# A change to a kernel

A Trainium2 kernel in raw Bass. Each change is traced through the code before it is run; then its result is given, and at the end why.

## The inputs

From the reference program:

~~~python
D_MODEL = 1024
BATCH = 1
SEQ = 256
DEPTH = 2
HEAD_DIM = 64
N_Q_HEADS = 8
N_KV_HEADS = 2
GQA_GROUP = N_Q_HEADS // N_KV_HEADS
ATTN_WIDTH = N_Q_HEADS * HEAD_DIM
KV_WIDTH = N_KV_HEADS * HEAD_DIM
WINDOW = 128
BLOCK = 128
CONV_WIDTH = D_MODEL - ATTN_WIDTH
CONV_KERNEL = 31
IN_PROJ_WIDTH = ATTN_WIDTH + 2 * KV_WIDTH + 2 * CONV_WIDTH
D_FF_DENSE = 2816
N_EXPERTS = 8
TOP_K = 2
D_FF_EXPERT = 3584
N_DENSE = (DEPTH + 1) // 2
N_MOE = DEPTH // 2
NORM_EPS = 1e-6
kernel_name = "hybrid_swa_sink_conformer_moe"
_drawn_inputs = setup_inputs
def setup_inputs(seed: int = 0) -> dict:
    key = jax.random.key(seed)
    ks = jax.random.split(key, 24)
    f32 = jnp.float32
    nrm = lambda k, shape, scale: jax.random.normal(k, shape, f32) * scale
    return {
        "x": nrm(ks[0], (BATCH, SEQ, D_MODEL), 1.0),
        "attn_norm_g": 1.0 + nrm(ks[1], (DEPTH, D_MODEL), 0.02),
        "w_in": nrm(ks[2], (DEPTH, D_MODEL, IN_PROJ_WIDTH), D_MODEL ** -0.5),
        "q_norm_g": 1.0 + nrm(ks[3], (DEPTH, HEAD_DIM), 0.02),
        "k_norm_g": 1.0 + nrm(ks[4], (DEPTH, HEAD_DIM), 0.02),
        "sinks": nrm(ks[5], (DEPTH, N_Q_HEADS), 0.5),
        "conv_w": nrm(ks[6], (DEPTH, CONV_KERNEL, CONV_WIDTH), CONV_KERNEL ** -0.5),
        "conv_b": nrm(ks[7], (DEPTH, CONV_WIDTH), 0.02),
        "conv_ln_g": 1.0 + nrm(ks[8], (DEPTH, CONV_WIDTH), 0.02),
        "conv_ln_b": nrm(ks[9], (DEPTH, CONV_WIDTH), 0.02),
        "w_out": nrm(ks[10], (DEPTH, D_MODEL, D_MODEL), D_MODEL ** -0.5),
        "ffn_norm_g": 1.0 + nrm(ks[11], (DEPTH, D_MODEL), 0.02),
        "dense_w_gate": nrm(ks[12], (N_DENSE, D_MODEL, D_FF_DENSE), D_MODEL ** -0.5),
        "dense_w_up": nrm(ks[13], (N_DENSE, D_MODEL, D_FF_DENSE), D_MODEL ** -0.5),
        "dense_w_down": nrm(ks[14], (N_DENSE, D_FF_DENSE, D_MODEL), D_FF_DENSE ** -0.5),
        "w_router": nrm(ks[15], (N_MOE, D_MODEL, N_EXPERTS), D_MODEL ** -0.5),
        "moe_w_gate": nrm(ks[16], (N_MOE, N_EXPERTS, D_MODEL, D_FF_EXPERT), D_MODEL ** -0.5),
        "moe_w_up": nrm(ks[17], (N_MOE, N_EXPERTS, D_MODEL, D_FF_EXPERT), D_MODEL ** -0.5),
        "moe_w_down": nrm(ks[18], (N_MOE, N_EXPERTS, D_FF_EXPERT, D_MODEL), D_FF_EXPERT ** -0.5),
    }
def setup_inputs(seed=0):
    import zlib
    import numpy as np
    out = dict(_drawn_inputs(seed))
    spreads = {}
    factors = {'q_norm_g': 3.058, 'k_norm_g': 5.324, 'sinks': 2.879}
    for name, (base, spread) in spreads.items():
        noise = np.random.default_rng([zlib.crc32(name.encode()), seed]).standard_normal(out[name].shape)
        drawn = base * np.exp(spread * noise) if base else spread * noise
        out[name] = __import__('jax').numpy.asarray(drawn.astype(out[name].dtype))
    for name, factor in factors.items():
        out[name] = (out[name] * factor).astype(out[name].dtype)
    return out
~~~

## The kernel

This version passes the check below. Parts that the changes do not touch are left out, as marked.

~~~python
from contextlib import ExitStack
import concourse.bass as bass
from concourse import mybir
F32 = mybir.dt.float32
F32R = mybir.dt.float32r
I32 = mybir.dt.int32
ALU = mybir.AluOpType
ACT = mybir.ActivationFunctionType
AX = mybir.AxisListType
P = 128
WINDOW = 128
RAW_RING = 6
# ... lines 13 to 15 left out
def hybrid_trunk(nc, x, attn_norm_g, w_in, q_norm_g, k_norm_g, sinks, conv_w, conv_b, conv_ln_g,
                 conv_ln_b, w_out, ffn_norm_g, dense_w_gate, dense_w_up, dense_w_down,
                 w_router, moe_w_gate, moe_w_up, moe_w_down, out):
    _, S, D = x.shape
    L, _, IN_W = w_in.shape
    HD = q_norm_g.shape[1]
    NH = sinks.shape[1]
    TAPS, CW = conv_w.shape[1], conv_w.shape[2]
    AW = NH * HD
    KVW = (IN_W - AW - 2 * CW) // 2
# ... lines 26 to 28 left out
    NB = S // P
    KC = D // P
# ... lines 31 to 38 stand in the diff
    EG = EFF // 512
    S_FRONT = [0, FRONT_SLOTS + 3 * DG]
    S_DENSE = FRONT_SLOTS
    S_MOE = S_FRONT[1] + FRONT_SLOTS
# ... lines 43 to 47 left out
    with ExitStack() as ctx:
        def sb(name, shape, dt=F32):
            return ctx.enter_context(nc.sbuf_tensor(name, shape, dt))
        def sem(name):
            return ctx.enter_context(nc.semaphore(name))
        raw = sb("raw", [P, RAW_RING, SLOT])
# ... lines 54 to 76 stand in the diff
        ss = sb("ss", [P, 4, NB])
# ... lines 78 to 84 left out
        wr = sb("wr", [P, KC, NE])
# ... lines 86 to 109 left out
        ps = ctx.enter_context(nc.psum_tensor("ps", [P, 8, 512], F32))
# ... lines 111 to 118 stand in the diff
        q_n = h_flat[:, 0:NB * AW].rearrange("p (b n) -> p b n", b=NB)
        q_sq = h_flat[:, D:D + NB * AW].rearrange("p (b n) -> p b n", b=NB)
        ln_sq = sig
        ln_sd = h_flat[:, D:D + S]
        ln_r = h_flat[:, D + S:D + 2 * S]
        k_sq = work_a[:, 0:NB * KVW].rearrange("p (b n) -> p b n", b=NB)
# ... lines 125 to 133 stand in the diff
        onehot = work_b[:, 0:NB * NE * P].rearrange("p (b e c) -> p b e c", b=NB, e=NE)
        hT_plain = work_a[:, 0:KC * S].rearrange("p (k t) -> p k t", k=KC)
# ... lines 136 to 148 stand in the diff
        w_high_done = sem("w_high_done")
        w_low_done = sem("w_low_done")
        w_used = sem("w_used")
        pool_consts = sem("pool_consts")
        dve_consts = sem("dve_consts")
        prm_turned = sem("prm_turned")
        prm_ready = sem("prm_ready")
# ... lines 156 to 158 left out
        h_done = sem("h_done")
        h_turned = sem("h_turned")
        hT_high_done = sem("hT_high_done")
# ... lines 162 to 170 stand in the diff
        qk_rms_done = sem("qk_rms_done")
        qk_step = sem("qk_step")
        qk_turned = sem("qk_turned")
        qkT_done = sem("qkT_done")
        scored = sem("scored")
        biased = sem("biased")
# ... lines 177 to 184 left out
        cat_high_done = sem("cat_high_done")
        cat_low_done = sem("cat_low_done")
        ln_sum = sem("ln_sum")
        ln_step = sem("ln_step")
        ln_sq_done = sem("ln_sq_done")
        ln_sd_done = sem("ln_sd_done")
        silu_c = sem("silu_c")
        x_added = sem("x_added")
# ... lines 193 to 213 left out
        zeros_stored = sem("zeros_stored")
# ... lines 215 to 218 left out
        w_in_v = w_in.rearrange("l (k p) n -> l p k n", p=P)
# ... lines 220 to 223 left out
        eg_v = moe_w_gate.rearrange("o e (k p) f -> (o e) p k f", p=P)
        eu_v = moe_w_up.rearrange("o e (k p) f -> (o e) p k f", p=P)
# ... lines 226 to 228 left out
        VAL, GATE = AW + 2 * KVW, AW + 2 * KVW + CW
# ... lines 230 to 240 left out
        def head_place(h):
            return h % 2 * (NH // 2) + h // 2
# ... lines 243 to 248 left out
        def _(sp):
            def load(s, src, k, i=None, per=0):
                if s >= RAW_RING:
                    sp.wait_ge(w_low_done, at(i, per, s - RAW_RING + 1))
                if i is not None:
                    sp.sem_inc(slot_claimed, 1)
# ... lines 255 to 275 stand in the diff
                for j in range(2):
                    load(s + j, ed_v[e, :, 4 * g + 2 * j:4 * g + 2 * j + 2, :], 2, i, per)
            def expert_steps(s, experts, following, i, per):
                groups = [(e, g) for e in experts for g in range(EG)]
                for n, (e, g) in enumerate(groups):
                    after = groups[n + 1] if n + 1 < len(groups) else following
                    if after is not None:
                        gate_up(s + 6 * n, *after, i, per)
                    down(s + 6 * n + (4 if after is not None else 0), e, g, i, per)
# ... lines 285 to 304 stand in the diff
                    dense_down(S_DENSE + 4 + 3 * u, i * 4 + 2 * u, i)
            dense_down(S_DENSE + 3 * DG - 1, 2 * (DG - 1))
# ... lines 307 to 313 stand in the diff
            with sp.Fori(0, NE // 2 - 1) as i:
                expert_steps(S_MOE + 4, (i * 2, i * 2 + 1), (i * 2 + 2, 0), i, PAIR)
            expert_steps(S_MOE + 4 + (NE // 2 - 1) * PAIR, (NE - 2, NE - 1), None, None, 0)
            overflow_passes(sp, passes_in_all(sp), one_pass)
            for t in range(NB):
                sp.wait_ge(combined, 2 * t + 2)
                sp.dma_start(out_v[:, t, :], xr[:, t, :]).then_inc(out_stored, 16)
            sp.wait_ge(out_stored, 16 * NB)
        @block.gpsimd
        def _(pool):
# ... lines 324 to 343 left out
                               pattern=[[-1, 2 * P]], channel_multiplier=1).then_inc(pool_consts, 1)
# ... lines 345 to 358 stand in the diff
            pool.memset(cacc[:, :, :], 0.0).then_inc(pool_consts, 1)
            pool.wait_ge(pool_consts, 13)
            for m in range(MAX_OVER):
                pool.dma_start(y_dram[(NE + m) * P:(NE + m + 1) * P, :], cacc[:, :, :].rearrange("p c t -> p (c t)")).then_inc(zeros_stored, 16)
            pool.wait_ge(zeros_stored, 16 * MAX_OVER)
# ... lines 364 to 382 left out
        def _(act):
            def high(s, i=None, per=0):
                act.wait_ge(landed[s % RAW_RING], at(i, per // RAW_RING * 16, 16 * (s // RAW_RING + 1)))
                if s >= PART_RING:
                    act.wait_ge(w_used, at(i, per, s - PART_RING + 1))
                act.activation(w_part[0][:, s % PART_RING, :], raw[:, s % RAW_RING, :], ACT.Copy).then_inc(w_high_done, 1)
            def norm(q, slots, split=True):
                for b in range(NB):
# ... lines 391 to 394 left out
                    act.activation(h_td[:, b, :], xr[:, b, :], ACT.Square, accum_out=ss[:, q, b:b + 1]).then_inc(sq_done, 1)
                    act.wait_ge(sq_done, 2 * q + b + 1)
                    act.activation(rms[:, q, b:b + 1], ss[:, q, b:b + 1], ACT.Sqrt, scale=1.0 / D, bias=eps_t[:, :]).then_inc(rms_done, 1)
                for j in range(KC // 2):
# ... lines 399 to 401 left out
                    src = ps[:, j, :].rearrange("p (k t) -> p k t", k=2)
                    if split:
# ... lines 404 to 422 stand in the diff
                    norm(0, (0, 1))
                    high(2)
# ... lines 425 to 491 stand in the diff
                load_table(ACT.Sqrt)
            def gather_high(i, per, e):
                for j in range(2):
                    act.wait_ge(gathered, at(i, 2 * per, 2 * e + j + 1))
                    act.activation(xg[0][:, 4 * j:4 * j + 4, e % 2, :], ps[:, (3, 6)[j], :].rearrange("p (k c) -> p k c", k=4), ACT.Copy).then_inc(xg_high_done, 1)
# ... lines 497 to 571 left out
        def _(dve):
# ... lines 573 to 577 left out
            def low(s, i=None, per=0):
                dve.wait_ge(w_high_done, at(i, per, s + 1))
                r, q = s % RAW_RING, s % PART_RING
                dve.tensor_tensor(w_part[1][:, q, :], raw[:, r, :], w_part[0][:, q, :], ALU.subtract).then_inc(w_low_done, 1)
            def norm(q, slots, split=True):
                if q > 0:
                    for b in range(NB):
                        if b == 0:
# ... lines 586 to 592 stand in the diff
                    dve.wait_ge(gain_loaded[q % 2], 16 * (q // 2 + 1))
                    dve.scalar_tensor_tensor(out=h_td[:, b, :], in0=xr[:, b, :], scalar=rstd[:, q, b:b + 1],
                                             in1=gnorm[:, q % 2, :], op0=ALU.mult, op1=ALU.mult).then_inc(h_done, 1)
                if split:
                    for j in range(KC // 2):
# ... lines 598 to 600 left out
                        dve.tensor_tensor(hT[1][:, 2 * j:2 * j + 2, :], ps[:, j, :].rearrange("p (k t) -> p k t", k=2),
                                          hT[0][:, 2 * j:2 * j + 2, :], ALU.subtract).then_inc(hT_low_done, 1)
# ... lines 603 to 630 stand in the diff
                dve.tensor_scalar(mx[:, t, :], mx[:, t, :], -1.0, None, ALU.mult).then_inc(max_done, 1)
            def normalise(l, t):
# ... lines 633 to 635 left out
                dve.tensor_tensor(scores[t][:, :, 0:n], scores[t][:, :, 0:n],
                                  pinv[:, t, :].unsqueeze(2).to_broadcast([P, NH, n]), ALU.mult).then_inc(probs_done, 1)
            def front(l):
                b = S_FRONT[l]
                if l == 0:
                    norm(0, (0, 1))
# ... lines 642 to 665 stand in the diff
                link(dve.reciprocal(qkr[:, :], qkr[:, :]))
                kr = qkr[:, NB * NH:].rearrange("p (b g) -> p b g", b=NB).unsqueeze(3).to_broadcast([P, NB, NKV, HD])
                k_ps = ps[:, 2, :].rearrange("p (b m d) -> p b m d", b=NB, d=HD)[:, :, 0:NKV, :]
                for r in range(2):
                    dve.tensor_tensor(kdup[:, :, :, r, :], k_ps, kr, ALU.mult).then_inc(qk_ready, 1)
# ... lines 671 to 694 stand in the diff
                low(b + 10)
                for c in range(0, CC, 2):
                    dve.wait_ge(cat_high_done, 4 * l + 3 + c // 2)
                    dve.tensor_tensor(cat[1][:, CC + c:CC + c + 2, :], cacc[:, c:c + 2, :], cat[0][:, CC + c:CC + c + 2, :], ALU.subtract).then_inc(cat_low_done, 1)
# ... lines 699 to 751 left out
            def expert_steps(s, n, e, experts, following, i, pers):
                per_s, per_n, per_e = pers
                for k in range(experts * EG):
# ... lines 755 to 767 left out
                    dve.wait_ge(w_used, at(i, per_s, t + 4))
                    dve.wait_ge(silu_done, at(i, per_n, DG + n + k + 2))
                    dve.tensor_tensor(prod_t, ps[:, 1, :], silu_t, ALU.mult).then_inc(prod_done, 1)
                    low(t + 6, i, per_s)
                    low(t + 7, i, per_s)
            dve.memset(eps_t[:, :], EPS).then_inc(dve_consts, 1)
# ... lines 774 to 780 stand in the diff
            norm(1, (b + 1, b + 2))
            low(b + 3)
            dve.wait_ge(w_used, b + 2)
            dve.wait_ge(silu_done, 1)
            dve.tensor_tensor(prod_t, ps[:, 1, :], silu_t, ALU.mult).then_inc(prod_done, 1)
            dve.wait_ge(act_high_done, 1)
            dve.tensor_tensor(act_part[1][:, 0, :], prod_t, act_part[0][:, 0, :], ALU.subtract).then_inc(act_low_done, 1)
# ... lines 788 to 842 left out
        def _(pe):
            def mm(out_, lhsT, rhs, start, stop=False):
                return pe.matmul(out_, lhsT, rhs, start=start, stop=stop, skip_group_check=True)
            def terms(out_, tokens, tidx, weights, widx, start, stop, weights_move=True):
                for n, (a, w) in enumerate(TERMS):
                    x_ = tokens[a][tidx]
                    w_ = weights[w][widx]
                    lhsT, rhs = (x_, w_) if weights_move else (w_, x_)
                    last = mm(out_, lhsT, rhs, start and n == 0, stop and n == 2)
                return last
            def slot(s, k, i=None, per=0):
                pe.wait_ge(w_low_done, at(i, per, s + 1))
                return [part_slot(0, s, k), part_slot(1, s, k)]
            def order(last_slot):
                return [(0, 0), (0, 1), (1, 0), (1, 1)] if last_slot else [(0, 0), (1, 0), (0, 1), (1, 1)]
            def norm_turn(q):
                for b in range(NB):
                    pe.wait_ge(h_done, 2 * q + b + 1)
                    for k in range(KC):
                        last = pe.transpose(ps[:, k // 2, (k % 2) * S + b * P:(k % 2) * S + (b + 1) * P],
                                            h_td[:, b, k * P:(k + 1) * P], ident[:, :])
                        if b == 1 and k % 2:
                            last.then_inc(h_turned, 1)
# ... lines 866 to 959 stand in the diff
                project(2)
# ... lines 961 to 987 left out
            def gate_up(s, r, i, per):
                for m in range(2):
                    for j in range(2):
                        w = slot(s + 2 * m + j, 4, i, per)
                        for k in range(4):
                            last = terms(ps[:, m, :], xg, (slice(None), 4 * j + k, r, slice(None)), w, (slice(None), k, slice(None)),
                                         j == 0 and k == 0, j == 1 and k == 3)
                        last.then_inc(w_used, 1)
# ... lines 996 to 1096 left out
~~~

## The check

Each version is built for the chip and then run in the instruction-level simulator with its race detector on. The run must end, and the outputs must be finite and agree with the reference within bounds. A version can fail by a data race, a semaphore race, a deadlock, NaN or inf, wrong values, a read of memory that it has not written, or a refusal by the build. The simulator fills memory that was never written with NaN and refuses most reads of bytes that still belong to an earlier tile.

## Change 1, to the kernel above

~~~diff
--- before.py
+++ after.py
@@ -31,8 +31,13 @@
     CC = CW // P
     HP = NH // 2
     PAD = TAPS - 1
+    QUAD = 32
+    TG = (TAPS + 3) // 4
+    CG = CW // QUAD
+    REP = S + 4 * (TG - 1)
+    OUT_BANK = (0, 6)
+    T1_BANK = (0, 1, 6, 7)
     EPS = 1e-6
-    NPRM = TAPS + 3
     assert NB == 2 and KC == 8 and CC == 4 and HD == 64 and NKV == 2 and NH == 8 and L == 2
     FRONT_SLOTS = 11
     DG = DFF // 256
@@ -54,23 +59,25 @@
         w_part = [sb("w_high", [P, PART_RING, SLOT], F32R), sb("w_low", [P, PART_RING, SLOT], F32R)]
         xr = sb("xr", [P, NB, D])
         h_td = sb("h_td", [P, NB, D])
-        hT = [sb("hT_high", [P, KC, S], F32R), sb("hT_low", [P, KC, S], F32R)]
+        hT_both = sb("hT_both", [P, CG * REP], F32R)
         cat = [sb("cat_high", [P, KC, S], F32R), sb("cat_low", [P, KC, S], F32R)]
         act_part = [sb("act_high", [P, 2, 512], F32R), sb("act_low", [P, 2, 512], F32R)]
         gnorm = sb("gnorm", [P, 2, D])
-        hpad = sb("hpad", [P, CC, PAD + S])
+        hpad = sb("hpad", [P, CC, PAD + S + 2])
         cacc = sb("cacc", [P, CC, S])
         v_sb = sb("v_sb", [P, NB, KVW])
         sc0 = sb("sc0", [P, NH, P + 1])
         work_a = sb("work_a", [P, 3072])
         work_b = sb("work_b", [P, NH * (2 * P + 1)])
-        warm = sb("warm", [P, 2])
+        warm = sb("warm", [P, 16])
         ndist = sb("ndist", [P, 2 * P])
         ident = sb("ident", [P, P])
         ones = sb("ones", [P, P])
         mean_w = sb("mean_w", [P, P])
         tri = sb("tri", [P, P])
-        pcol = sb("pcol", [P, L, CC, NPRM])
+        pcol = sb("pcol", [P, 3, L, CC])
+        taps = sb("taps", [P, L, TG, CC, 4])
+        mask = sb("mask", [P, QUAD])
         qkg = sb("qkg", [P, 2, L])
         sink_b = sb("sink_b", [P, L, NH])
         eps_t = sb("eps_t", [P, 1])
@@ -111,8 +118,8 @@
         MAX_OVER = (2 * S) // (P + 1)
         y_dram = nc.dram_tensor("y_slots", ((NE + MAX_OVER) * P, D), F32, kind="Internal").ap()
         zero_r = sb("zero_r", [P, P], F32R)
-        CONST_LOADS = 16 * 11
-        DVE_CONSTS = 5
+        CONST_LOADS = 16 * (3 + 4)
+        DVE_CONSTS = 7
         GATHER_AT = 3
         h_flat = h_td[:, :, :].rearrange("p b d -> p (b d)")
         sig = h_flat[:, 0:CC * S].rearrange("p (c t) -> p c t", c=CC)
@@ -125,9 +132,12 @@
         kdup = work_a[:, 512:1024].rearrange("p (b g r d) -> p b g r d", b=NB, g=NKV, r=2)
         kT = work_a[:, 1024:1536].rearrange("p (g t) -> p g t", g=NKV)
         qT = work_a[:, 2048:3072].rearrange("p (j t) -> p j t", j=HP)
-        prm = work_b[0:NPRM, 0:L * CW].rearrange("n (l c) -> n l c", l=L)
-        head_rows = work_b[0:2 * L, L * CW:L * CW + 2 * HD]
-        HEAD_COLS = L * CC * NPRM
+        hT = [hT_both[:, n * KC * S:(n + 1) * KC * S].rearrange("p (k t) -> p k t", k=KC) for n in range(2)]
+        hrep = hT_both[:, :].bitcast(F32).rearrange("p (c g s) -> p c g s", c=CC, g=4)
+        tap_rows = work_b[:, 0:L * P].rearrange("n (l m) -> n l m", l=L)
+        VEC = 3 * L * CC
+        vec_rows = work_b[0:VEC + 2 * L, L * P:(L + 1) * P]
+        wconv = gnorm[:, :, :].rearrange("p h (i g m) -> p h i g m", i=TG, g=4)
         pT = work_a[:, :].rearrange("p (m h q) -> p m h q", m=3, h=NH)
         sc1 = work_b[:, :].rearrange("p (h s) -> p h s", h=NH)
         scores = [sc0[:, :, :], sc1]
@@ -136,13 +146,14 @@
         y_sb = work_a[:, 0:D]
         silu_t = work_a[:, 2048:2560]
         prod_t = work_a[:, 2560:3072]
-        xg = [t[:, :, :].rearrange("p k (r c) -> p k r c", r=2) for t in hT]
+        xg = [t.rearrange("p k (r c) -> p k r c", r=2) for t in hT]
         y_rows = raw[:, 0:4, 0:D]
-        products = [gnorm[:, m // 2, m % 2 * 2 * S:(m % 2 + 1) * 2 * S].rearrange("p (c t) -> p c t", c=2) for m in range(4)]
         x_loaded = [sem("x_loaded0"), sem("x_loaded1")]
         block0_projected = sem("block0_projected")
         ident_ready = sem("ident_ready")
         consts_loaded = sem("consts_loaded")
+        taps_loaded = sem("taps_loaded")
+        sinks_loaded = sem("sinks_loaded")
         gain_loaded = [sem("gain_loaded0"), sem("gain_loaded1")]
         landed = [sem(f"landed{i}") for i in range(RAW_RING)]
         slot_claimed = sem("slot_claimed")
@@ -162,9 +173,10 @@
         hT_low_done = sem("hT_low_done")
         sig_done = sem("sig_done")
         glu_done = sem("glu_done")
-        conv_dve = sem("conv_dve")
-        conv_pool = sem("conv_pool")
-        product_done = sem("product_done")
+        replicated = sem("replicated")
+        wconv_built = sem("wconv_built")
+        conv_done = sem("conv_done")
+        conv_copied = sem("conv_copied")
         qk_sq_done = sem("qk_sq_done")
         v_done = sem("v_done")
         qk_ss_done = sem("qk_ss_done")
@@ -255,21 +267,29 @@
                 sp.dma_start(raw_slot(s, k), src).then_inc(landed[s % RAW_RING], 16)
             def front(l):
                 b = S_FRONT[l]
-                for n, col in enumerate((VAL, GATE, 0)):
+                for j in range(2):
+                    load(b + j, w_in_v[l, :, 4 * j:4 * j + 4, 0:512], 4)
+                if l == 0:
+                    constants()
+                load(b + 2, w_in_v[l, :, :, AW:AW + 2 * KVW], 8)
+                for n, col in enumerate((VAL, GATE)):
                     for j in range(2):
-                        load(b + 2 * n + j, w_in_v[l, :, 4 * j:4 * j + 4, col:col + 512], 4)
-                    if l == 0 and n == 0:
-                        constants()
-                load(b + 6, w_in_v[l, :, :, AW:AW + 2 * KVW], 8)
+                        load(b + 3 + 2 * n + j, w_in_v[l, :, 4 * j:4 * j + 4, col:col + 512], 4)
                 for j in range(4):
                     load(b + 7 + j, w_out_v[l, :, 2 * j:2 * j + 2, :], 2)
+            def replicate(l):
+                sp.wait_ge(glu_done, l + 1)
+                for j in range(4):
+                    for g in range(4):
+                        sp.dma_start(hrep[QUAD * j:QUAD * (j + 1), :, g, :], hpad[QUAD * g:QUAD * (g + 1), :, j:j + REP]).then_inc(replicated, 16)
             def dense_gate_up(s, col, i=None):
                 load(s, dg_v[:, :, bass.ds(col, 256)], 8, i, 6)
                 load(s + 1, du_v[:, :, bass.ds(col, 256)], 8, i, 6)
             def dense_down(s, row, i=None):
                 load(s, dd_v[:, bass.ds(row, 2), :], 2, i, 6)
-            def gate_up(s, e, g, i, per):
-                for n, v in enumerate((eg_v, eu_v)):
+            def gate_up(s, e, g, i, per, half=(0, 1)):
+                for n in half:
+                    v = (eg_v, eu_v)[n]
                     for j in range(2):
                         load(s + 2 * n + j, v[e, :, 4 * j:4 * j + 4, 512 * g:512 * g + 512], 4, i, per)
             def down(s, e, g, i, per):
@@ -285,20 +305,20 @@
             def bcast(ap):
                 return ap.partition_broadcast(P)
             def constants():
-                sp.dma_start(prm[0:TAPS, :, :], conv_w.rearrange("l k c -> k l c")).then_inc(consts_loaded, 16)
                 for r, v in enumerate((conv_b, conv_ln_g, conv_ln_b)):
-                    sp.dma_start(prm[TAPS + r:TAPS + r + 1, :, :], v.rearrange("(o l) c -> o l c", o=1)).then_inc(consts_loaded, 16)
+                    sp.dma_start(vec_rows[L * CC * r:L * CC * (r + 1), :], v.rearrange("l (c p) -> (l c) p", p=P)).then_inc(consts_loaded, 16)
                 for r in range(2):
                     for n, g in enumerate((q_norm_g, k_norm_g)):
-                        sp.dma_start(head_rows[n * L:(n + 1) * L, r * HD:(r + 1) * HD], g).then_inc(consts_loaded, 16)
+                        sp.dma_start(vec_rows[VEC + n * L:VEC + (n + 1) * L, r * HD:(r + 1) * HD], g).then_inc(consts_loaded, 16)
                 for l in range(L):
-                    sp.dma_start(sink_b[:, l, :], bcast(sinks[l])).then_inc(consts_loaded, 16)
-                sp.dma_start(wr[:, :, :], w_router.rearrange("o (k p) e -> p (o k) e", p=P)).then_inc(consts_loaded, 16)
+                    sp.dma_start(sink_b[:, l, :], bcast(sinks[l])).then_inc(sinks_loaded, 16)
+                sp.dma_start(wr[:, :, :], w_router.rearrange("o (k p) e -> p (o k) e", p=P)).then_inc(sinks_loaded, 16)
             sp.dma_start(xr[:, 0, :], x_v[:, 0, :]).then_inc(x_loaded[0], 16)
             sp.dma_start(gnorm[:, 0, :], bcast(attn_norm_g[0])).then_inc(gain_loaded[0], 16)
             sp.dma_start(xr[:, 1, :], x_v[:, 1, :]).then_inc(x_loaded[1], 16)
             front(0)
             dense_gate_up(S_DENSE, 0)
+            replicate(0)
             with sp.Fori(0, (DG - 1) // 2) as i:
                 for u in range(2):
                     dense_gate_up(S_DENSE + 2 + 3 * u, i * 512 + 256 * (u + 1), i)
@@ -307,7 +327,9 @@
             sp.wait_ge(h_done, 4)
             sp.dma_start(gnorm[:, 0, :], bcast(attn_norm_g[1])).then_inc(gain_loaded[0], 16)
             front(1)
-            gate_up(S_MOE, 0, 0, None, 0)
+            gate_up(S_MOE, 0, 0, None, 0, (0,))
+            replicate(1)
+            gate_up(S_MOE, 0, 0, None, 0, (1,))
             def one_pass(e, m):
                 gate_up(S_OVER, e, 0, m, OVER)
                 expert_steps(S_OVER + 4, (e,), None, m, OVER)
@@ -345,14 +367,21 @@
             pool.wait_ge(pool_consts, 11)
             pool.affine_select(out=ndist[:, :], in_=ndist[:, :], compare_op=ALU.is_ge, fill=-1e30, base=WINDOW - 1 - P,
                                pattern=[[1, 2 * P]], channel_multiplier=-1).then_inc(pool_consts, 1)
+            pool.wait_ge(dve_consts, DVE_CONSTS)
+            for l in range(L):
+                for i in range(TG):
+                    n = min(4, TAPS - 4 * i)
+                    pool.dma_start(tap_rows[CG * i:CG * (i + 1), l, 0:QUAD * n].rearrange("g (j c) -> g j c", j=n),
+                                   conv_w[l, 4 * i:4 * i + n, :].rearrange("j (g c) -> g j c", c=QUAD)).then_inc(taps_loaded, 16)
             def conv(l):
-                for tap in range(1, TAPS):
-                    n = TAPS * l + tap
-                    pool.wait_ge(product_done, 2 * (n + 1))
-                    if tap > 1:
-                        pool.wait_ge(conv_pool, n - 1 - l)
-                    pool.tensor_tensor(cacc[:, 2:4, :], cacc[:, 2:4, :], products[tap % 4], ALU.add).then_inc(conv_pool, 1)
-                pool.wait_ge(conv_pool, (TAPS - 1) * (l + 1))
+                pool.wait_ge(h_done, 4 * l + 2)
+                pool.wait_ge(prm_ready, 4)
+                for c in range(CC):
+                    if c > 1:
+                        pool.wait_ge(conv_done, CC * l + c - 1)
+                    pool.tensor_tensor(wconv[:, c % 2], mask[:, :].unsqueeze(1).unsqueeze(1).to_broadcast([P, TG, 4, QUAD]),
+                                       taps[:, l, :, c, :].unsqueeze(3).to_broadcast([P, TG, 4, QUAD]), ALU.mult).then_inc(wconv_built, 1)
+                pool.wait_ge(conv_done, CC * (l + 1))
                 pool.dma_start(gnorm[:, 1, :], ffn_norm_g[l].partition_broadcast(P)).then_inc(gain_loaded[1], 16)
             conv(0)
             pool.wait_ge(cat_low_done, 4)
@@ -404,19 +433,13 @@
                         act.activation(hT[0][:, 2 * j:2 * j + 2, :], src, ACT.Copy).then_inc(hT_high_done, 1)
                     else:
                         act.activation(hT_plain[:, 2 * j:2 * j + 2, :], src, ACT.Copy).then_inc(hT_plain_done, 1)
-            def multiply(l, first, end):
-                for tap in range(first, end):
-                    if tap > 4:
-                        act.wait_ge(conv_pool, (TAPS - 1) * l + tap - 4)
-                    for c in range(2, CC):
-                        w = pcol[:, l, c, tap:tap + 1]
-                        src = hpad[:, c, tap:tap + S]
-                        if tap == 0:
-                            act.activation(cacc[:, c, :], src, ACT.Identity, scale=w, bias=pcol[:, l, c, TAPS:TAPS + 1]).then_inc(product_done, 1)
-                        else:
-                            act.activation(products[tap % 4][:, c - 2, :], src, ACT.Copy, scale=w).then_inc(product_done, 1)
+            def conv_copy(l, c):
+                act.wait_ge(conv_done, CC * l + c // 2 * 2 + 2)
+                act.activation(cacc[:, c, :], ps[:, 4 + c // 2, c % 2 * S:(c % 2 + 1) * S], ACT.Identity, bias=pcol[:, 0, l, c:c + 1]).then_inc(conv_copied, 1)
+            tables = [0]
             def load_table(function):
-                act.activation(warm[:, 0:1], eps_t[:, :], function)
+                tables[0] += 1
+                act.activation(warm[:, tables[0] - 1:tables[0]], eps_t[:, :], function)
             def front(l):
                 b = S_FRONT[l]
                 if l == 0:
@@ -425,67 +448,62 @@
                 else:
                     norm(2, (b + 2,))
                 high(b + 3)
+                act.wait_ge(w_used, b + 2)
+                act.activation(q_sq, ps[:, 0:2, :], ACT.Square).then_inc(qk_sq_done, 1)
                 high(b + 4)
-                high(b + 5)
-                act.wait_ge(w_used, b + 4)
-                act.activation(sig, ps[:, 6:8, :].rearrange("p a (c t) -> p (a c) t", c=2), ACT.Sigmoid).then_inc(sig_done, 1)
-                high(b + 6)
-                act.wait_ge(glu_done, l + 1)
-                if l == 0:
-                    act.wait_ge(prm_ready, 3)
-                else:
-                    act.wait_ge(zeros_stored, 16 * MAX_OVER)
-                multiply(l, 0, 5)
-                high(b + 7)
-                act.wait_ge(w_used, b + 6)
-                act.activation(q_sq, ps[:, 0:2, :], ACT.Square).then_inc(qk_sq_done, 1)
-                multiply(l, 5, 8)
-                load_table(ACT.Sqrt)
-                act.wait_ge(w_used, b + 7)
+                act.wait_ge(w_used, b + 3)
                 kv = ps[:, 2, :].rearrange("p (b n) -> p b n", b=NB)
                 act.activation(k_sq, kv[:, :, 0:KVW], ACT.Square).then_inc(qk_sq_done, 1)
+                act.activation(v_sb[:, :, :], kv[:, :, KVW:2 * KVW], ACT.Copy).then_inc(v_done, 1)
                 act.wait_ge(qk_ss_done, 2 * l + 2)
                 act.activation(qkr[:, :], qkss[:, :], ACT.Sqrt, scale=1.0 / HD, bias=eps_t[:, :]).then_inc(qk_rms_done, 1)
-                multiply(l, 8, 10)
-                multiply(l, 10, 11)
+                high(b + 5)
+                high(b + 6)
+                load_table(ACT.Sigmoid)
                 act.wait_ge(qk_turned, 2 * l + 1)
                 act.activation(kT[:, :, :], ps[:, 3, :].rearrange("p (g t) -> p g t", g=NKV), ACT.Copy, scale=qkg[:, 1, l:l + 1]).then_inc(qkT_done, 1)
-                act.activation(v_sb[:, :, :], kv[:, :, KVW:2 * KVW], ACT.Copy).then_inc(v_done, 1)
-                multiply(l, 11, 12)
                 act.wait_ge(qk_turned, 2 * l + 2)
-                act.activation(qT[:, :, :], ps[:, 4:6, :].rearrange("p a (j t) -> p (a j) t", j=2), ACT.Copy, scale=qkg[:, 0, l:l + 1]).then_inc(qkT_done, 1)
-                multiply(l, 12, 16)
+                act.activation(qT[:, :, :], ps[:, 0:2, :].rearrange("p a (j t) -> p (a j) t", j=2), ACT.Copy, scale=qkg[:, 0, l:l + 1]).then_inc(qkT_done, 1)
+                high(b + 7)
+                act.wait_ge(w_used, b + 7)
+                act.activation(sig, ps[:, 6:8, :].rearrange("p a (c t) -> p (a c) t", c=2), ACT.Sigmoid).then_inc(sig_done, 1)
+                load_table(ACT.Exp)
                 high(b + 8)
-                multiply(l, 16, 21)
-                load_table(ACT.Exp)
                 for t in range(NB):
-                    if t:
-                        multiply(l, 21, 26)
                     act.wait_ge(max_done, NB * l + t + 1)
                     for h in range(NH):
                         act.activation(scores[t][:, h, :], scores[t][:, h, :], ACT.Exp, bias=mx[:, t, h:h + 1],
                                        accum_out=psums[:, t, h:h + 1]).then_inc(exp_done, 1)
-                for m in range(3):
+                def turn_copied(m):
                     act.wait_ge(p_turned, 3 * l + m + 1)
-                    bank = (4, 0, 2)[m]
+                    bank = (2, 0, 6)[m]
                     act.activation(pT[:, m, :, :], ps[:, bank:bank + 2, :].rearrange("p a (h q) -> p (a h) q", h=4), ACT.Copy).then_inc(pT_done, 1)
-                    if m == 0:
-                        multiply(l, 26, TAPS)
-                for t in range(NB):
+                def attended(t):
                     act.wait_ge(pv_done, NB * l + t + 1)
-                    act.activation(cat[0][:, 0:HP, t * P:(t + 1) * P], ps[:, 6 + t, :].rearrange("p (j q) -> p j q", j=HP), ACT.Copy).then_inc(cat_high_done, 1)
+                    act.activation(cat[0][:, 0:HP, t * P:(t + 1) * P], ps[:, 2 + t, :].rearrange("p (j q) -> p j q", j=HP), ACT.Copy).then_inc(cat_high_done, 1)
+                if l:
+                    act.wait_ge(zeros_stored, 16 * MAX_OVER)
+                turn_copied(0)
+                conv_copy(l, 0)
+                conv_copy(l, 1)
+                attended(0)
                 high(b + 9)
+                conv_copy(l, 2)
+                conv_copy(l, 3)
+                turn_copied(1)
+                turn_copied(2)
+                attended(1)
                 load_table(ACT.Sqrt)
                 act.wait_ge(ln_step, 2 * l + 1)
                 act.activation(ln_sq, cacc[:, :, :], ACT.Square).then_inc(ln_sq_done, 1)
                 act.wait_ge(ln_sum, 2 * l + 2)
-                act.activation(ln_sd, ps[:, 1, 0:S], ACT.Sqrt, bias=eps_t[:, :]).then_inc(ln_sd_done, 1)
+                act.activation(ln_sd, ps[:, 5, 0:S], ACT.Sqrt, bias=eps_t[:, :]).then_inc(ln_sd_done, 1)
                 high(b + 10)
                 load_table(ACT.Silu)
                 act.wait_ge(ln_step, 2 * l + 2)
                 for c in range(CC):
-                    act.activation(cacc[:, c, :], cacc[:, c, :], ACT.Silu, scale=pcol[:, l, c, TAPS + 1:TAPS + 2],
-                                   bias=pcol[:, l, c, TAPS + 2:TAPS + 3]).then_inc(silu_c, 1)
+                    act.activation(cacc[:, c, :], cacc[:, c, :], ACT.Silu, scale=pcol[:, 1, l, c:c + 1],
+                                   bias=pcol[:, 2, l, c:c + 1]).then_inc(silu_c, 1)
                     if c % 2:
                         act.wait_ge(silu_c, CC * l + c + 1)
                         act.activation(cat[0][:, CC + c - 1:CC + c + 1, :], cacc[:, c - 1:c + 1, :], ACT.Copy).then_inc(cat_high_done, 1)
@@ -586,7 +604,8 @@
                             dve.wait_ge(block0_projected, q)
                         else:
                             dve.wait_ge(w_used, (S_DENSE, S_FRONT[1], S_MOE)[q - 1])
-                        dve.tensor_tensor(xr[:, b, :], xr[:, b, :], ps[:, 4 + 2 * b:6 + 2 * b, :].rearrange("p a n -> p (a n)"), ALU.add).then_inc(x_added, 1)
+                        bank = OUT_BANK[b] if q % 2 else 4 + 2 * b
+                        dve.tensor_tensor(xr[:, b, :], xr[:, b, :], ps[:, bank:bank + 2, :].rearrange("p a n -> p (a n)"), ALU.add).then_inc(x_added, 1)
                 for b in range(NB):
                     dve.wait_ge(rms_done, 2 * q + b + 1)
                     link(dve.reciprocal(rstd[:, q, b:b + 1], rms[:, q, b:b + 1]))
@@ -603,28 +622,16 @@
                 if q > 0:
                     for slot in slots:
                         low(slot)
-            def conv(l, first, end):
-                for tap in range(first, end):
-                    for c in range(2):
-                        n = 2 * (TAPS * l + tap) + c
-                        w = pcol[:, l, c, tap:tap + 1]
-                        src = hpad[:, c, tap:tap + S]
-                        if tap == 0:
-                            dve.tensor_scalar(cacc[:, c, :], src, w, pcol[:, l, c, TAPS:TAPS + 1],
-                                              ALU.mult, ALU.add).then_inc(conv_dve, 1)
-                        else:
-                            dve.wait_ge(conv_dve, n - 1)
-                            dve.scalar_tensor_tensor(out=cacc[:, c, :], in0=src, scalar=w, in1=cacc[:, c, :],
-                                                     op0=ALU.mult, op1=ALU.add).then_inc(conv_dve, 1)
             def bias_and_max(l, t):
                 n = P * (t + 1)
                 dve.wait_ge(pool_consts, 12)
                 dve.wait_ge(scored, NB * l + t + 1)
-                banks = ps[:, 0:4, :] if t else ps[:, 6:8, :]
-                raw_s = banks.rearrange("p a (h s) -> p (a h) s", s=n)
+                per_bank = 512 // n
                 for h in range(NH):
+                    m = head_place(h)
+                    raw_s = ps[:, T1_BANK[m // per_bank] if t else 2 + m // per_bank, m % per_bank * n:(m % per_bank + 1) * n]
                     dve.scalar_tensor_tensor(out=scores[t][:, h, 0:n], in0=ndist[:, 2 * P - n:2 * P], scalar=2.0 ** (-8.0 * (h + 1) / NH),
-                                             in1=raw_s[:, head_place(h), :], op0=ALU.mult, op1=ALU.add).then_inc(biased, 1)
+                                             in1=raw_s, op0=ALU.mult, op1=ALU.add).then_inc(biased, 1)
                 dve.tensor_copy(scores[t][:, :, n], sink_b[:, l, :]).then_inc(biased, 1)
                 dve.wait_ge(biased, (NH + 1) * (NB * l + t + 1))
                 link(dve.tensor_reduce(mx[:, t, :], scores[t], AX.X, ALU.max))
@@ -642,24 +649,10 @@
                     low(2)
                 else:
                     norm(2, (b + 2,))
-                for j in range(3, 6):
-                    low(b + j)
-                dve.wait_ge(sig_done, l + 1)
-                dve.tensor_tensor(hpad[:, :, PAD:PAD + S], ps[:, 4:6, :].rearrange("p a (c t) -> p (a c) t", c=2), sig, ALU.mult).then_inc(glu_done, 1)
-                dve.wait_ge(glu_done, l + 1)
-                low(b + 6)
-                if l == 0:
-                    dve.wait_ge(prm_turned, 1)
-                    dve.tensor_copy(pcol[:, :, :, :].rearrange("p l c n -> p (l c n)"), ps[:, 3, 0:HEAD_COLS]).then_inc(prm_ready, 1)
-                    dve.tensor_scalar(qkg[:, 0, :], ps[:, 3, HEAD_COLS:HEAD_COLS + L], HD ** -0.5, None, ALU.mult).then_inc(prm_ready, 1)
-                    dve.tensor_copy(qkg[:, 1, :], ps[:, 3, HEAD_COLS + L:HEAD_COLS + 2 * L]).then_inc(prm_ready, 1)
-                    dve.wait_ge(prm_ready, 3)
-                else:
-                    dve.wait_ge(zeros_stored, 16 * MAX_OVER)
-                conv(l, 0, 5)
+                low(b + 3)
                 dve.wait_ge(qk_sq_done, 2 * l + 1)
                 dve.tensor_reduce(qkss[:, 0:NB * NH], q_sq.rearrange("p b (h d) -> p (b h) d", d=HD), AX.X, ALU.add).then_inc(qk_ss_done, 1)
-                conv(l, 5, 7)
+                low(b + 4)
                 dve.wait_ge(qk_sq_done, 2 * l + 2)
                 dve.tensor_reduce(qkss[:, NB * NH:], k_sq.rearrange("p b (h d) -> p (b h) d", d=HD), AX.X, ALU.add).then_inc(qk_ss_done, 1)
                 dve.wait_ge(qk_rms_done, l + 1)
@@ -671,24 +664,31 @@
                 q3 = q_n.rearrange("p b (h d) -> p (b h) d", d=HD)
                 dve.tensor_tensor(q3, ps[:, 0:2, :].rearrange("p b (h d) -> p (b h) d", d=HD),
                                   qkr[:, 0:NB * NH].unsqueeze(2).to_broadcast([P, NB * NH, HD]), ALU.mult).then_inc(qk_ready, 1)
-                conv(l, 7, 13)
+                if l == 0:
+                    dve.wait_ge(prm_turned, 1)
+                    dve.tensor_copy(taps[:, :, :, :, :].rearrange("p l i c g -> p (l i c g)"), ps[:, 3, 0:L * P]).then_inc(prm_ready, 1)
+                    dve.tensor_copy(pcol[:, :, :, :].rearrange("p v l c -> p (v l c)"), ps[:, 3, L * P:L * P + VEC]).then_inc(prm_ready, 1)
+                    dve.tensor_scalar(qkg[:, 0, :], ps[:, 3, L * P + VEC:L * P + VEC + L], HD ** -0.5, None, ALU.mult).then_inc(prm_ready, 1)
+                    dve.tensor_copy(qkg[:, 1, :], ps[:, 3, L * P + VEC + L:L * P + VEC + 2 * L]).then_inc(prm_ready, 1)
+                low(b + 5)
+                low(b + 6)
                 low(b + 7)
-                conv(l, 13, 16)
+                dve.wait_ge(sig_done, l + 1)
+                dve.tensor_tensor(hpad[:, :, PAD:PAD + S], ps[:, 4:6, :].rearrange("p a (c t) -> p (a c) t", c=2), sig, ALU.mult).then_inc(glu_done, 1)
+                if l == 0:
+                    dve.wait_ge(sinks_loaded, 16 * 3)
                 bias_and_max(l, 0)
-                conv(l, 16, 20)
+                bias_and_max(l, 1)
                 normalise(l, 0)
-                bias_and_max(l, 1)
-                conv(l, 20, 24)
+                low(b + 8)
                 normalise(l, 1)
-                conv(l, 24, TAPS)
+                low(b + 9)
                 for t in range(NB):
                     dve.wait_ge(cat_high_done, 4 * l + t + 1)
-                    dve.tensor_tensor(cat[1][:, 0:HP, t * P:(t + 1) * P], ps[:, 6 + t, :].rearrange("p (j q) -> p j q", j=HP),
+                    dve.tensor_tensor(cat[1][:, 0:HP, t * P:(t + 1) * P], ps[:, 2 + t, :].rearrange("p (j q) -> p j q", j=HP),
                                       cat[0][:, 0:HP, t * P:(t + 1) * P], ALU.subtract).then_inc(cat_low_done, 1)
-                low(b + 8)
                 dve.wait_ge(ln_sum, 2 * l + 1)
-                dve.tensor_tensor(cacc[:, :, :], cacc[:, :, :], ps[:, 0, 0:S].unsqueeze(1).to_broadcast([P, CC, S]), ALU.subtract).then_inc(ln_step, 1)
-                low(b + 9)
+                dve.tensor_tensor(cacc[:, :, :], cacc[:, :, :], ps[:, 4, 0:S].unsqueeze(1).to_broadcast([P, CC, S]), ALU.subtract).then_inc(ln_step, 1)
                 dve.wait_ge(ln_sd_done, l + 1)
                 link(dve.reciprocal(ln_r, ln_sd))
                 dve.tensor_tensor(cacc[:, :, :], cacc[:, :, :], ln_r.unsqueeze(1).to_broadcast([P, CC, S]), ALU.mult).then_inc(ln_step, 1)
@@ -774,7 +774,11 @@
             dve.memset(ones[:, :], 1.0).then_inc(dve_consts, 1)
             dve.memset(mean_w[:, :], 1.0 / CW).then_inc(dve_consts, 1)
             dve.memset(hpad[:, :, 0:PAD], 0.0).then_inc(dve_consts, 1)
+            dve.memset(hpad[:, :, PAD + S:], 0.0).then_inc(dve_consts, 1)
+            dve.memset(tap_rows[3 * QUAD:4 * QUAD, :, 3 * QUAD:4 * QUAD], 0.0).then_inc(dve_consts, 1)
             dve.memset(zero_r[:, :].bitcast(F32), 0.0).then_inc(dve_consts, 1)
+            dve.wait_ge(ident_ready, 2)
+            dve.tensor_reduce(mask[:, :], ident[:, :].rearrange("p (j c) -> p c j", c=QUAD), AX.X, ALU.add).then_inc(prm_ready, 1)
             front(0)
             b = S_DENSE
             low(b)
@@ -866,94 +870,111 @@
             def front(l):
                 b = S_FRONT[l]
                 norm_turn(2 * l)
-                for m in range(2):
+                for j in range(2):
+                    w = slot(b + j, 4)
+                    pe.wait_ge(hT_low_done, 8 * l + 2 * j + 2)
+                    for k in range(4):
+                        for t in range(NB):
+                            last = terms(ps[:, t, :], hT, (slice(None), 4 * j + k, slice(t * P, (t + 1) * P)), w, (slice(None), k, slice(None)),
+                                         j == 0 and k == 0, j == 1 and k == 3)
+                    last.then_inc(w_used, 1)
+                w = slot(b + 2, 8)
+                for k in range(8):
+                    for t in range(NB):
+                        last = terms(ps[:, 2, t * 2 * KVW:(t + 1) * 2 * KVW], hT, (slice(None), k, slice(t * P, (t + 1) * P)), w, (slice(None), k, slice(None)),
+                                     k == 0 and t == 0, k == 7)
+                last.then_inc(w_used, 1)
+                if l == 0:
+                    pe.wait_ge(consts_loaded, CONST_LOADS)
+                    pe.wait_ge(taps_loaded, 16 * L * TG)
+                    for m in range(L):
+                        pe.transpose(ps[:, 3, m * P:(m + 1) * P], tap_rows[:, m, :], ident[:, :])
+                    pe.transpose(ps[:, 3, L * P:L * P + VEC + 2 * L], vec_rows, ident[0:VEC + 2 * L, 0:VEC + 2 * L]).then_inc(prm_turned, 1)
+                def channels(m):
                     for j in range(2):
-                        w = slot(b + 2 * m + j, 4)
-                        if m == 0:
-                            pe.wait_ge(hT_low_done, 8 * l + 2 * j + 2)
+                        w = slot(b + 3 + 2 * m + j, 4)
                         for c in range(CC):
                             o = ps[:, 4 + 2 * m + c // 2, (c % 2) * S:(c % 2 + 1) * S]
                             for k in range(4):
                                 last = terms(o, hT, (slice(None), 4 * j + k, slice(None)), w, (slice(None), k, slice(c * P, (c + 1) * P)),
                                              j == 0 and k == 0 and c % 2 == 0, j == 1 and k == 3, weights_move=False)
                         last.then_inc(w_used, 1)
+                channels(0)
                 if l == 0:
-                    pe.wait_ge(consts_loaded, CONST_LOADS)
-                    for m in range(L):
-                        for c in range(CC):
-                            o = (m * CC + c) * NPRM
-                            pe.transpose(ps[:, 3, o:o + NPRM], prm[:, m, c * P:(c + 1) * P], ident[0:NPRM, 0:NPRM])
-                    pe.transpose(ps[:, 3, HEAD_COLS:HEAD_COLS + 2 * L], head_rows, ident[0:2 * L, 0:2 * L]).then_inc(prm_turned, 1)
-                for j in range(2):
-                    w = slot(b + 4 + j, 4)
-                    for k in range(4):
-                        for t in range(NB):
-                            last = terms(ps[:, t, :], hT, (slice(None), 4 * j + k, slice(t * P, (t + 1) * P)), w, (slice(None), k, slice(None)),
-                                         j == 0 and k == 0, j == 1 and k == 3)
-                    last.then_inc(w_used, 1)
-                w = slot(b + 6, 8)
-                for k in range(8):
-                    for t in range(NB):
-                        last = terms(ps[:, 2, t * 2 * KVW:(t + 1) * 2 * KVW], hT, (slice(None), k, slice(t * P, (t + 1) * P)), w, (slice(None), k, slice(None)),
-                                     k == 0 and t == 0, k == 7)
-                last.then_inc(w_used, 1)
-                if l == 0:
-                    pe.wait_ge(prm_ready, 3)
+                    pe.wait_ge(prm_ready, 5)
                 pe.wait_ge(qk_ready, 3 * l + 2)
                 for t in range(NB):
                     for g in range(NKV):
                         last = pe.transpose(ps[:, 3, g * S + t * P:g * S + (t + 1) * P], kdup[:, t, g].rearrange("p r d -> p (r d)"), ident[:, :])
                 last.then_inc(qk_turned, 1)
                 pe.wait_ge(qk_ready, 3 * l + 3)
-                pe.wait_ge(glu_done, l + 1)
                 for t in range(NB):
                     for j in range(HP):
-                        last = pe.transpose(ps[:, 4 + j // 2, (j % 2) * S + t * P:(j % 2) * S + (t + 1) * P], q_n[:, t, j * P:(j + 1) * P], ident[:, :])
+                        last = pe.transpose(ps[:, j // 2, (j % 2) * S + t * P:(j % 2) * S + (t + 1) * P], q_n[:, t, j * P:(j + 1) * P], ident[:, :])
                 last.then_inc(qk_turned, 1)
+                channels(1)
                 pe.wait_ge(qkT_done, 2 * l + 2)
                 pe.wait_ge(v_done, l + 1)
                 for t in range(NB):
                     n = P * (t + 1)
                     per_bank = 512 // n
+                    if t:
+                        pe.wait_ge(sig_done, l + 1)
                     for h in range(NH):
                         r, m = h % 2, head_place(h)
-                        o = ps[:, (0 if t else 6) + m // per_bank, (m % per_bank) * n:(m % per_bank + 1) * n]
+                        o = ps[:, T1_BANK[m // per_bank] if t else 2 + m // per_bank, (m % per_bank) * n:(m % per_bank + 1) * n]
                         last = mm(o, qT[r * HD:(r + 1) * HD, h // 2, t * P:(t + 1) * P], kT[r * HD:(r + 1) * HD, h // (NH // NKV), 0:n], True, True)
                     last.then_inc(scored, 1)
-                for m, (t, kb, bank) in enumerate(((0, 0, 4), (1, 0, 0), (1, 1, 2))):
+                def conv_chunk(c):
+                    pe.wait_ge(wconv_built, CC * l + c + 1)
+                    for i in range(TG):
+                        for g in range(4):
+                            last = mm(ps[QUAD * g:QUAD * (g + 1), 4 + c // 2, c % 2 * S:(c % 2 + 1) * S], wconv[:, c % 2, i, g, :],
+                                      hrep[:, c, g, 4 * i:4 * i + S], i == 0, i == TG - 1)
+                    last.then_inc(conv_done, 1)
+                def turn_probs(m):
+                    t, kb, bank = ((0, 0, 2), (1, 0, 0), (1, 1, 6))[m]
                     pe.wait_ge(probs_done, NB * l + t + 1)
                     for h in range(NH):
                         last = pe.transpose(ps[:, bank + h // 4, (h % 4) * P:(h % 4 + 1) * P], scores[t][:, h, kb * P:(kb + 1) * P], ident[:, :])
                     last.then_inc(p_turned, 1)
-                    if m == 1:
-                        continue
+                def attend(t):
                     pe.wait_ge(pT_done, 3 * l + (1, 3)[t])
                     for g in range(NKV):
                         for r in range(2):
                             h0 = g * (NH // NKV) + r
-                            o = ps[r * HD:(r + 1) * HD, 6 + t, 2 * g * P:(2 * g + 2) * P]
+                            o = ps[r * HD:(r + 1) * HD, 2 + t, 2 * g * P:(2 * g + 2) * P]
                             for kb in range(t + 1):
                                 last = mm(o, v_sb[:, kb, g * HD:(g + 1) * HD], pT[:, t + kb, h0:h0 + 3:2, :], kb == 0, kb == t)
                     last.then_inc(pv_done, 1)
+                pe.wait_ge(replicated, 16 * 16 * (l + 1))
+                conv_chunk(0)
+                conv_chunk(1)
+                turn_probs(0)
+                conv_chunk(2)
+                attend(0)
+                conv_chunk(3)
+                turn_probs(1)
+                turn_probs(2)
                 def project(j):
                     w = slot(b + 7 + j, 2)
                     for t, k in order(j == 3):
                         for hf in range(2):
-                            last = terms(ps[:, 4 + 2 * t + hf, :], cat, (slice(None), 2 * j + k, slice(t * P, (t + 1) * P)), w, (slice(None), k, slice(hf * 512, (hf + 1) * 512)),
+                            last = terms(ps[:, OUT_BANK[t] + hf, :], cat, (slice(None), 2 * j + k, slice(t * P, (t + 1) * P)), w, (slice(None), k, slice(hf * 512, (hf + 1) * 512)),
                                          j == 0 and k == 0, j == 3 and k == 1)
                         if j == 3 and (t, k) == (0, 1):
                             last.then_inc(block0_projected, 1)
                     last.then_inc(w_used, 1)
-                pe.wait_ge(conv_dve, 2 * TAPS * (l + 1))
-                pe.wait_ge(conv_pool, (TAPS - 1) * (l + 1))
+                pe.wait_ge(conv_copied, CC * (l + 1))
                 for c in range(CC):
-                    last = mm(ps[:, 0, 0:S], mean_w[:, :], cacc[:, c, :], c == 0, c == CC - 1)
+                    last = mm(ps[:, 4, 0:S], mean_w[:, :], cacc[:, c, :], c == 0, c == CC - 1)
                 last.then_inc(ln_sum, 1)
+                attend(1)
                 pe.wait_ge(cat_low_done, 4 * l + 2)
                 project(0)
                 pe.wait_ge(ln_sq_done, l + 1)
                 for c in range(CC):
-                    last = mm(ps[:, 1, 0:S], mean_w[:, :], ln_sq[:, c, :], c == 0, c == CC - 1)
+                    last = mm(ps[:, 5, 0:S], mean_w[:, :], ln_sq[:, c, :], c == 0, c == CC - 1)
                 last.then_inc(ln_sum, 1)
                 project(1)
                 pe.wait_ge(cat_low_done, 4 * l + 3)
~~~

### Trace

1. Hunks in order.
- Constants: `QUAD=32`, `TG=8`, `CG=16`, `REP=256+28=284`, `OUT_BANK=(0,6)`, `T1_BANK=(0,1,6,7)`.
- Buffers: `hT_both` [128, 4544] F32R replaces the `hT` pair; `hpad` rows become 288; new `taps`, `mask`; `pcol` reshaped; `warm` 16 wide.
- `CONST_LOADS=112`, `DVE_CONSTS=7`.
- Views: `hT`, `hrep` on `hT_both`; `tap_rows`, `vec_rows` on `work_b`; `wconv` on `gnorm`.
- Semaphores: `taps_loaded`, `sinks_loaded`, `replicated`, `wconv_built`, `conv_done`, `conv_copied`.
- SP: slot order q, kv, VAL, GATE; `replicate`; `gate_up` in halves; constants.
- Pool: tap DMAs; `conv` builds `wconv`.
- ACT: `conv_copy`; front reordered; banks moved.
- DVE: `OUT_BANK`, score banks, parameter copies, two memsets, `mask`.
- PE: front reordered, `conv_chunk`, `turn_probs`, `attend`, `project`.

2. Counts. `constants` makes 3+4 DMAs on `consts_loaded`: 112, equal to `CONST_LOADS`. `sinks_loaded` gets 3 DMAs, waited at 48. Tap DMAs: 16, waited at 256. Memsets: eps, ones, mean_w, two on `hpad`, `tap_rows`, `zero_r`: 7. `replicated`: 256 per layer. Each printed wait takes the full count.

3. Shapes and tap rows. `hT` spans 4096 of 4544 columns; `hrep` is 4×4×284=4544. The `hpad` read `j:j+REP` ends at 287 ≤ 288; columns 0–29 and 286–287 are memset. For i=7, n=3: the DMA writes partitions 112–127, columns 0–95; the memset covers partitions 96–127, columns 96–127; the i=6 DMA overwrites 96–111 after `pool.wait_ge(dve_consts, DVE_CONSTS)`. All 128×256 cells are written. `vec_rows` is 28×128, all written. Both memset and matmul outputs start on quadrant boundaries.

4. Values. `taps[32j+c', l, i, c, g]` is `conv_w[l, 4i+j, 128c+32g+c']`, since row 16i+4c+g matches `(i c g)`. `hrep[32j+c', c, g, s]` is `hpad[32g+c', c, j+s]`. The matmul sums over j tap 4i+j times `hpad[.., 4i+j+t]`, with tap 31 zero: the convolution. Groups g lie in different quadrants; the Trainium skill, "PSUM — Partial Sum Buffer", makes those independent, and a start clears bits, not data, so chunk 1 leaves chunk 0 intact.

5. `prm_ready`. `mask` gives 1; copies of `taps`, `pcol`, `qkg`, `qkg` give 2–5. Does Pool's wait at 4 cover `mask` and `taps`? All increments come from DVE's FIFO queue, so 4 includes them. PE waits 5 before overwriting bank 3. ACT reaches `qkg` through `qk_turned`, behind that wait.

6. Ring progress, l=0. SP loads slot 12 after `w_low_done≥7`; `low(6)` precedes the GLU, so `replicate(0)` is reached. `PART_RING` is left out; `high(b+9)` needs at most slot b+7 used if the ring is 2, which `project(0)` gives only after `cat_low_done≥2`, needing `attended(1)` behind `high(b+9)`. The earlier `high(b+3)`, `high(b+4)` pattern of the passing code (`high(b+5)` before `w_used, b+4`) fits a ring of 3 or more; with 3, `high(9)` needs `w_used≥7`, met by `channels(1)`. `high(6)` needs `w_used≥4` (first VAL slot, needing `low(3)`), met; `channels(0)` second half needs `low(4)`, issued before the k reduce. `high(10)` needs `w_used≥8`, `project(0)`, which precedes `ln_sum` 2. For l=1, b+12 loads after `low(b+6)`, same as l=0. No cycle appears.

7. `hrep` over `hT`. `replicate` waits `glu_done`, behind `sig_done`, behind `w_used≥b+7`, the last matmul reading `hT`. The next `hT` write is norm(1), behind `h_turned`, after the conv matmuls in PE order. Ordered.

8. `wconv` over `gnorm`. `h_done≥4l+2` covers the read of `gnorm[:,0]`. For l=1, `h_done≥6` covers norm(1)'s read of `gnorm[:,1]`. c=2 waits `conv_done≥4l+1`, c=3 waits 4l+2. The gain DMA into half 1 waits `conv_done≥4`. The SP DMA `gnorm[:,0]←attn_norm_g[1]` waits `h_done≥4`, from norm(1), which waits `gain_loaded[1]`, behind `conv_done≥4`. Closed by that chain.

9. `sig` against `q_n`. Both lie in `h_flat[0:1024]`. Sigmoid writes after `w_used≥b+7`; `channels(1)` follows the q transposes on PE, so their reads of `q_n` are done. `q_sq` after `w_used≥b+2`, which follows `norm_turn`.

10. Banks 0–1, q path. ACT squares them, DVE reads after `qk_rms_done`; PE overwrites after `qk_ready≥3l+3`; ACT copies `qT`; scores t=1 come after `qkT_done`. Ordered.

11. Bank 2 between ACT and DVE. ACT: `k_sq`, then the `v_sb` copy, then the Sqrt that increments `qk_rms_done`. DVE reads `k_ps` after `qk_rms_done`; ACT is FIFO, so the v copy has finished. Scores t=0 into banks 2–3 follow `qkT_done`, `v_done`, and `qk_ready`. Closed.

12. Bank 3 at l=0. PE's parameter transposes follow the kv projection, which waited `hT_low_done≥4`, the last reader of norm's bank 3. Closed.

13. Banks 4–5. `channels(0)` writes; GLU reads; `conv_chunk` waits `replicated`, behind `glu_done`. `conv_copy(l,0)` waits `conv_done≥2`, so both chunks of bank 4 are done; c=2,3 wait 4. LN mean into bank 4 waits `conv_copied≥4`; bank 5 follows. For l=1, `channels(0)` follows norm(2)'s `x_added` reads through `h_done`.

14. Banks 6–7. Sigmoid reads; scores t=1 wait `sig_done`. `turn_probs(2)` waits `probs_done` of t=1, after `bias_and_max(l,1)` through `exp_done`. `project(0)` writes banks 0,1,6,7 after `attend(1)` waited `pT_done≥3`. Closed.

15. Banks 2–3, attention. `turn_probs(0)` waits `probs_done`, after `biased`. `attend(0)` writes bank 2 after `pT_done≥1`. `attend(1)` writes bank 3 after `pT_done≥3`; ACT and DVE read bank 2 then, a different bank. DVE reads bank 2+t after `cat_high_done`, so after ACT.

16. `work_a`. `pT[0]` is 0–1023 (`k_sq`, `kdup`), `pT[1]` covers `kT`, `pT[2]` is `qT`; all written after `p_turned`, which follows the score matmuls on PE.

17. `work_b`. `sc1` overwrites `tap_rows`/`vec_rows` after `scored`, after the parameter transposes.

18. `h_flat` later. `ln_sq=sig` is written after `ln_step`, far behind the GLU. `hpad` at l=1 is rewritten by the GLU; the l=0 replicate DMAs were waited on by PE at 256, and the chain runs through PE. `cacc` at l=1: ACT waits `zeros_stored`. At l=0 first writes are ACT's.

19. `load_table`. Each call writes a new `warm` column: per front Sigmoid, Exp, Sqrt, Silu and one closing Sqrt, 10 of 16. The first call reads `eps_t` after norm's Sqrt already used it.

20. Pool `wconv` reads `mask`, `taps` in SBUF only. `taps[:, l, :, c, :]` broadcast is a 4-dimensional pattern, [128,8,4,32], 1024 elements, matching `wconv[:, c%2]`.

21. Operand types. `hrep` is a bitcast F32 view, so the HWDGE copy is F32 to F32, not a cast. `wconv` and `hrep` enter the matmul as F32 on both sides. The same tensor, declared F32R, feeds F32R matmuls as `hT`; those bytes are rewritten by ACT and DVE as F32R before each such use. Whether the build refuses an F32R tensor that an unrounded DMA also writes, the Trainium skill does not say. The passing code writes `zero_r` through a bitcast memset, which is weaker evidence. Space grows by 448×4+ about 1.2 KiB; the total cannot be formed. Three semaphores go, six come.

22. Weighing. No race, cycle or wrong index shows in the printed lines. The riskiest new access is the replicate DMA into `hT_both`, closed for ordering by `sp.wait_ge(glu_done, l + 1)`; the open risk is a build refusal of that F32 write into an F32R tensor. The forecast is a pass.

Verdict before the run: it passes the check (chance of passing: 57 in 100).

### Result

The version passed the check. It also gave the right result on a Trainium2 chip.

## Why change 1 passed

A near version failed with a data race:

~~~text
PsumBankConflict: PSUM bank conflict (core 0): Activation READ(ps) and the earlier PE WRITE(ps) both use PSUM bank 4, partitions 0-31, and nothing orders them: the earlier instruction is PE instruction #376 and engine Activation is only synchronized with PE instructions through #367.
Prior Instruction I-4976 :  PE Matmult out=[dt.float32@ps_set+2304:[[4096, 32], [1, 256]]] in=[dt.float32@hT_both_set+1144:[[4544, 128], [1, 256]], dt.float32@gnorm_set+1280:[[2048, 128], [1, 32]]] start_tensor_calc=False stop_tensor_calc=False tile_size=(128, 32) tile_position=(0, 0) 
[cut]
~~~

From that version to this one:

~~~diff
--- before.py
+++ after.py
@@ -435,5 +435,5 @@
                         act.activation(hT_plain[:, 2 * j:2 * j + 2, :], src, ACT.Copy).then_inc(hT_plain_done, 1)
             def conv_copy(l, c):
-                act.wait_ge(conv_done, CC * l + c + 1)
+                act.wait_ge(conv_done, CC * l + c // 2 * 2 + 2)
                 act.activation(cacc[:, c, :], ps[:, 4 + c // 2, c % 2 * S:(c % 2 + 1) * S], ACT.Identity, bias=pcol[:, 0, l, c:c + 1]).then_inc(conv_copied, 1)
             tables = [0]
@@ -484,10 +484,10 @@
                 if l:
                     act.wait_ge(zeros_stored, 16 * MAX_OVER)
+                turn_copied(0)
                 conv_copy(l, 0)
                 conv_copy(l, 1)
-                turn_copied(0)
+                attended(0)
+                high(b + 9)
                 conv_copy(l, 2)
-                high(b + 9)
-                attended(0)
                 conv_copy(l, 3)
                 turn_copied(1)
~~~

The tightest place is PSUM banks 4 and 5, each shared by two convolution chunks. `conv_chunk(c)` writes `ps[QUAD * g:QUAD * (g + 1), 4 + c // 2, c % 2 * S:(c % 2 + 1) * S]`, so chunks 0 and 1 fill the two halves of bank 4 on all four quadrants.

The rule comes from the Trainium skill, "PSUM — Partial Sum Buffer": two engines must stay apart per bank and quadrant, even on disjoint columns. The line that keeps it is `act.wait_ge(conv_done, CC * l + c // 2 * 2 + 2)`. At l=0 it gives 2, 2, 4, 4, so ACT reads a bank only after both of its chunks are finished.

The near version waited `CC * l + c + 1`: 1, 2, 3, 4. The message names an Activation read and a PE matmul in bank 4, partitions 0-31. I-4976 writes `ps_set+2304` = 4×512+256, which is chunk 1, reading `hT_both_set+1144` = 4×284+8 and `gnorm_set+1280` = 1024+2×128, so i=2, g=0. The reader is `conv_copy(0, 0)`, released at `conv_done` 1. The PE matmuls and transposes of `front(0)` up to the end of chunk 0 number 16+48+48+3+96+4+8+96+16+32 = 367, so #367 is the last matmul of chunk 0, and #376 is the ninth matmul of chunk 1. Bank 5 has the same gap at c=2 (not run).

The passing version also gave the right result on a chip.

The trace in hindsight. The forecast was right. Step 13 decided it: `conv_done≥2` for bank 4, 4 for bank 5.

Step 11 holds. `v_done` is waited only by PE, but DVE reads bank 2 after `qk_rms_done`, which the Sqrt behind the `v_sb` copy in ACT's FIFO queue increments on completion; the race detector raised nothing there.

Step 12 misplaces one wait: `hT_low_done` at 4 is waited in the q projection at j=1, not in the kv projection. The kv projection and the parameter transposes follow it on PE, so the ordering stands.

Step 21 overstates the growth in space: `taps`, `mask`, `hpad` and `warm` add 1240 bytes a partition, but `pcol` shrinks from 272 to 24 floats, so the net beside 448×4 is 248 bytes, not about 1.2 KiB.

Step 6 guessed the left-out `PART_RING`. The result settles it, and the build accepted the F32 DMA into the F32R `hT_both`.

To carry over. When a change packs two matmul outputs into the column halves of one PSUM bank and another engine copies them out, check that the copy of the first half waits for the semaphore count of the second half's last PE write to that bank and quadrant, not just its own half, or that PE waits for that copy before it writes the second half.
